# A change to a kernel

A Trainium2 kernel in Tile. Each change is traced through the code before it is run; then its result is given, and at the end why.

## The inputs

From the reference program:

~~~python
D_MODEL = 2048
BATCH = 1
SEQ = 512
DEPTH = 1
POOL_WINDOWS = (2, 4, 8, 16)
POOL_GROUPS = 4
POOL_GROUP_DIM = D_MODEL // 16
POOL_WIDTH = POOL_GROUPS * POOL_GROUP_DIM
GDN_HEAD_DIM = 128
GDN_HEADS = (3 * D_MODEL // 8) // GDN_HEAD_DIM
GDN_WIDTH = GDN_HEADS * GDN_HEAD_DIM
GDN_CONV = 4
GDN_CHUNK = 64
LRU_BLOCK_DIM = 128
LRU_WIDTH = D_MODEL - POOL_WIDTH - GDN_WIDTH
LRU_BLOCKS = LRU_WIDTH // LRU_BLOCK_DIM
LRU_CONV = 4
LRU_C = 8.0
IN_SIZES = (POOL_WIDTH, GDN_WIDTH, GDN_WIDTH, GDN_WIDTH, GDN_WIDTH, GDN_HEADS, GDN_HEADS, LRU_WIDTH, LRU_WIDTH)
IN_COLS = POOL_WIDTH + 4 * GDN_WIDTH + 2 * GDN_HEADS + 2 * LRU_WIDTH
D_FF = 3 * D_MODEL
FFN_CONV = 3
EPS = 1e-6
kernel_name = 'hymba_pool_gdn_rglru_convffn'
_drawn_inputs = setup_inputs
def setup_inputs(seed: int = 0) -> dict:
    key = jax.random.key(seed)
    ks = jax.random.split(key, 24)
    f32 = jnp.float32
    L = DEPTH
    nrm = lambda k, shape, sc: jax.random.normal(k, shape, f32) * sc
    gain = lambda k, shape: 1.0 + 0.02 * jax.random.normal(k, shape, f32)
    dt = jnp.exp(jax.random.uniform(ks[8], (L, GDN_HEADS), f32, np.log(1e-3), np.log(1e-1)))
    a0 = jax.random.uniform(ks[17], (L, LRU_WIDTH), f32, 0.9, 0.999) ** (1.0 / LRU_C)
    return {
        'x': nrm(ks[0], (BATCH, SEQ, D_MODEL), 1.0),
        'norm1_w': gain(ks[1], (L, D_MODEL)),
        'w_in': nrm(ks[2], (L, D_MODEL, IN_COLS), D_MODEL ** -0.5),
        'pool_w': nrm(ks[3], (L, POOL_GROUPS, POOL_GROUP_DIM, POOL_GROUP_DIM), POOL_GROUP_DIM ** -0.5),
        'pool_b': nrm(ks[4], (L, POOL_GROUPS, POOL_GROUP_DIM), 0.01),
        'pool_scale': 0.5 + 0.05 * jax.random.normal(ks[5], (L, POOL_WIDTH), f32),
        'gdn_conv_w': nrm(ks[6], (L, GDN_CONV, 3 * GDN_WIDTH), GDN_CONV ** -0.5),
        'gdn_a_log': jnp.log(jax.random.uniform(ks[7], (L, GDN_HEADS), f32, 1.0, 16.0)),
        'gdn_dt_bias': dt + jnp.log(-jnp.expm1(-dt)),
        'gdn_norm_w': gain(ks[9], (L, GDN_HEAD_DIM)),
        'lru_conv_w': nrm(ks[10], (L, LRU_CONV, LRU_WIDTH), LRU_CONV ** -0.5),
        'lru_conv_b': nrm(ks[11], (L, LRU_WIDTH), 0.01),
        'lru_wa': nrm(ks[12], (L, LRU_BLOCKS, LRU_BLOCK_DIM, LRU_BLOCK_DIM), LRU_BLOCK_DIM ** -0.5),
        'lru_ba': nrm(ks[13], (L, LRU_WIDTH), 0.01),
        'lru_wx': nrm(ks[14], (L, LRU_BLOCKS, LRU_BLOCK_DIM, LRU_BLOCK_DIM), LRU_BLOCK_DIM ** -0.5),
        'lru_bx': nrm(ks[15], (L, LRU_WIDTH), 0.01),
        'lru_lambda': jnp.log(a0 / (1.0 - a0)),
        'w_out': nrm(ks[16], (L, D_MODEL, D_MODEL), D_MODEL ** -0.5),
        'norm2_w': gain(ks[18], (L, D_MODEL)),
        'ffn_up': nrm(ks[19], (L, D_MODEL, 2 * D_FF), D_MODEL ** -0.5),
        'ffn_conv_w': nrm(ks[20], (L, FFN_CONV, D_FF), FFN_CONV ** -0.5),
        'ffn_down': nrm(ks[21], (L, D_FF, D_MODEL), D_FF ** -0.5),
        'final_norm_w': gain(ks[22], (D_MODEL,)),
    }
def setup_inputs(seed=0):
    import zlib
    import numpy as np
    out = dict(_drawn_inputs(seed))
    spreads = {}
    factors = {'norm1_w': 3.662,
     'pool_b': 64.0,
     'gdn_norm_w': 6.837,
     'lru_conv_b': 2.936,
     'lru_ba': 64.0,
     'lru_bx': 64.0,
     'norm2_w': 11.508,
     'final_norm_w': 7.944,
     'pool_scale': 6.437}
    for name, (base, spread) in spreads.items():
        noise = np.random.default_rng([zlib.crc32(name.encode()), seed]).standard_normal(out[name].shape)
        drawn = base * np.exp(spread * noise) if base else spread * noise
        out[name] = __import__('jax').numpy.asarray(drawn.astype(out[name].dtype))
    for name, factor in factors.items():
        out[name] = (out[name] * factor).astype(out[name].dtype)
    return out
~~~

## The kernel

This version passes the check below. Parts that the changes do not touch are left out, as marked.

~~~python
from contextlib import ExitStack
import numpy as np
import concourse.bass as bass
import concourse.tile as tile
from concourse import mybir
F32 = mybir.dt.float32
F32R = mybir.dt.float32r
BF16 = mybir.dt.bfloat16
I32 = mybir.dt.int32
AF = mybir.ActivationFunctionType
ALU = mybir.AluOpType
AX = mybir.AxisListType
PSUM = bass.MemoryType.PSUM
DRAM = bass.MemoryType.DRAM
P = 128
S = 512
D = 2048
KT = D // P
NC = S // P
H = 6
NB = 6
NG = 4
WINS = (2, 4, 8, 16)
NFF = 48
EPS = 1e-6
NT = 11
NW = 4
_W = [("gcw", 72), ("lcw", 24), ("lcb", 6), ("lba", 6), ("lbx", 6), ("lam", 6), ("pb", 4), ("psc", 4),
      ("gnw", 1), ("fcw", 144), ("n2", 16), ("nf", 16)]
COL = {}
_o = 0
for _n, _w in _W:
    COL[_n] = _o
    _o += _w
NPRM = _o
U0, Q0, K0, V0, Z0, A0, XR0, GR0 = 0, 512, 1280, 2048, 2816, 3584, 3596, 4364
COL0 = {"u": U0, "q": Q0, "k": K0, "v": V0, "z": Z0, "xr": XR0, "gr": GR0}
ORDER = []
for _p, _u, _v in ((0, "xr0 gr0", "xr1 gr1 xr2"), (2, "gr2 xr3", "gr3 xr4 gr4"), (4, "xr5 gr5", "")):
    _l = [[(w[:2], int(w[2])) for w in t.split()] for t in (_u, _v)]
    ORDER += [("k", _p), ("k", _p + 1), ("q", _p), ("q", _p + 1)] + _l[0] + [("v", _p), ("v", _p + 1)] + _l[1]
ORDER += [("u", _g) for _g in range(NG)] + [("z", _h) for _h in range(H)]
UNITS = [(_k, _i, COL0[_k] + P * _i) for _k, _i in ORDER]
# ... lines 44 to 51 stand in the diff
INV_WAIT = 22.0
DOWN_GAP = 1.2
ND = 4
NWARM = 14
Y1, Y2, Y3 = 2.2, 2.8, 2.2
MANUAL = {mybir.EngineType.PE, mybir.EngineType.SP}
def bc(ap, n):
    return ap.unsqueeze(2).broadcast_to([ap.shape[0], ap.shape[1], n])
class Body:
    def __init__(self, tc, io):
        self.tc, self.nc, self.io = tc, tc.nc, io
        self.now, self.cos, self.polling = 0.0, [], False
    def spawn(self, gen):
        self.cos.append([self.now, gen])
        self.poll()
    def poll(self):
        if self.polling:
            return
        self.polling = True
        for co in list(self.cos):
            if co[0] <= self.now and co in self.cos:
# ... lines 73 to 91 left out
    def rsqrt(self, out, a, tag, n, iters=3):
# ... lines 93 to 96 left out
        nc.vector.tensor_scalar(y.bitcast(I32), t.bitcast(I32), -1, 0x5F3759DF, op0=ALU.mult, op1=ALU.add)
        for i in range(iters):
            nc.vector.scalar_tensor_tensor(out=t, in0=y, scalar=-0.5, in1=y, op0=ALU.mult, op1=ALU.mult)
            nc.vector.tensor_tensor(out=t, in0=t, in1=a, op=ALU.mult)
            nc.vector.scalar_tensor_tensor(out=out if i == iters - 1 else y, in0=t, scalar=1.5, in1=y,
                                           op0=ALU.add, op1=ALU.mult)
    def softplus(self, pool, out, x, n, tag, sign=1.0):
# ... lines 104 to 111 left out
        nc.vector.tensor_scalar(s, u, 2.0, None, op0=ALU.add)
# ... lines 113 to 116 left out
        for k in (15, 13, 11, 9, 7, 5, 3, 1):
            nc.vector.tensor_tensor(out=u, in0=u, in1=z, op=ALU.mult)
            nc.vector.tensor_scalar(u, u, 1.0 / k, None, op0=ALU.add)
        nc.vector.tensor_tensor(out=u, in0=u, in1=s, op=ALU.mult)
        nc.vector.tensor_scalar(ab, x, sign, 0.0, op0=ALU.mult, op1=ALU.max)
        nc.vector.scalar_tensor_tensor(out=out, in0=u, scalar=2.0, in1=ab, op0=ALU.mult, op1=ALU.add)
    def token_rstd(self, ssum, pool, tag, out):
        nc = self.nc
        n = ssum.shape[1] // P
        pt = self.aux.tile([P, S], F32, tag="aux", name=f"ps_{tag}")
        for c in range(n):
            nc.tensor.matmul(pt[:, c:c + 1], ssum[:, c * P:(c + 1) * P], self.ones[:, 0:1], start=True, stop=True)
            self.now += 0.43
        ms = pool.tile([P, n], F32, tag=f"ms{n}", name=f"ms_{tag}")
        nc.vector.tensor_scalar(ms, pt[:, 0:n], 1.0 / D, EPS, op0=ALU.mult, op1=ALU.add)
# ... lines 132 to 134 left out
        ps = self.aux.tile([P, S], F32, tag="aux", name=f"{tag}_ps")
        for c in range(n):
            self.mm_s(ps[:, c * P:(c + 1) * P], rt[:, c:c + 1].broadcast_to([P, P]), self.ident)
        nc.scalar.copy(out=out, in_=ps[:, 0:n * P])
        self.rtok = rt
    def prep(self, src, name, pre="w"):
        nc = self.nc
        raw = self.wp.tile([P, 1024], F32, tag="raw", name=f"raw_{name}", bufs=3)
        nc.sync.dma_start(out=raw, in_=src)
        pool, n = (self.wp, NW) if pre == "w" else (self.wd, ND)
        hi = pool.tile([P, 1024], F32R, tag=pre + "hi", name=f"hi_{name}", bufs=n)
        lo = pool.tile([P, 1024], F32R, tag=pre + "lo", name=f"lo_{name}", bufs=n)
        nc.scalar.copy(out=hi, in_=raw)
        nc.vector.tensor_tensor(out=lo, in0=raw, in1=hi.bitcast(F32), op=ALU.subtract)
        return hi, lo
    def prep_half(self, src, i, name):
        return self.prep(src[:, 8 * i:8 * i + 8, :].rearrange("p k c -> p (k c)"), f"{name}_{i}")
    def prep_unit(self, src, name):
        return [self.prep_half(src, i, name) for i in range(2)]
    def mm3(self, ps, hi, lo, sl, a, b, start, stop):
        nc = self.nc
        nc.tensor.matmul(ps, hi[:, sl], a, start=start, stop=False)
        nc.tensor.matmul(ps, hi[:, sl], b, start=False, stop=False)
        nc.tensor.matmul(ps, lo[:, sl], a, start=False, stop=stop)
    def gemm(self, units, ah, al, before=None):
        for kt in range(KT):
            if before is not None:
                before(kt)
            sl = slice((kt % 8) * P, (kt % 8) * P + P)
            for ps, wts in units:
                hi, lo = wts[kt // 8]
                self.mm3(ps, hi, lo, sl, ah[kt], al[kt], kt == 0, kt == KT - 1)
                self.step(3 * T_R)
    def prm(self, name, i=0):
        return self.prmt[:, COL[name] + i:COL[name] + i + 1]
    def square_into(self, ssum, x, pool, d, tag, bufs, eng):
        nc = self.nc
        if d == 0:
            nc.scalar.activation(ssum, x, AF.Square)
            return
        sq = pool.tile([P, ssum.shape[1]], F32, tag=tag, name=f"sq{d}", bufs=bufs)
        nc.scalar.activation(sq, x, AF.Square)
        eng.tensor_tensor(out=ssum, in0=ssum, in1=sq, op=ALU.add)
    def split(self, x, n, name, scale=None):
        nc = self.nc
        h = self.ap_.tile([P, S], F32R, tag=f"ah{n}", name=f"{name}h{n}")
        l = self.ap_.tile([P, S], F32R, tag=f"al{n}", name=f"{name}l{n}")
        if scale is None:
            nc.scalar.copy(out=h, in_=x)
            nc.vector.tensor_tensor(out=l, in0=x, in1=h.bitcast(F32), op=ALU.subtract)
        else:
            nc.scalar.activation(h, x, AF.Copy, scale=scale)
            nc.vector.scalar_tensor_tensor(out=l, in0=x, scalar=scale, in1=h.bitcast(F32),
                                           op0=ALU.mult, op1=ALU.subtract)
        return h, l
    def run(self):
        tc, nc, io = self.tc, self.nc, self.io
        with ExitStack() as ctx:
            pool = lambda name, **k: ctx.enter_context(tc.tile_pool(name=name, **k))
            self.cp = cp = pool("const", bufs=1)
            self.sm = pool("small", bufs=1)
            self.wp = pool("wts", bufs=1)
            self.ap_ = pool("acts", bufs=1)
            self.mm = pool("mm", bufs=4, space=PSUM)
            self.aux = pool("aux", bufs=4, space=PSUM)
            self.dr = pool("scratch", bufs=1, space=DRAM)
            ctx.enter_context(tc.manual_schedule(engines=MANUAL))
# ... lines 202 to 207 left out
    def psum(self, name):
        return self.mm.tile([P, S], F32, tag="mm", name=name)
    def auxt(self, name):
        return self.aux.tile([P, NC, P], F32, tag="aux", name=name)
    def tmp(self, name, shape=None, dt=F32):
        return self.tp.tile(shape or [P, S], dt, tag="t", name=name, bufs=NT)
    def parts(self, x, hi, lo):
        self.nc.scalar.copy(out=hi, in_=x)
        self.nc.vector.tensor_tensor(out=lo, in0=x, in1=hi.bitcast(F32), op=ALU.subtract)
    def in_phase(self):
        tc, nc, io = self.tc, self.nc, self.io
        with ExitStack() as ctx:
            pool = lambda name, **k: ctx.enter_context(tc.tile_pool(name=name, **k))
# ... lines 221 to 228 left out
            ah, al = [], []
            wts = {0: [], 1: []}
            wab = self.tmp("wab", [P, KT, 12])
            wab2 = [self.gp.tile([P, 8, P], F32R, tag=("LT", "T")[i], name=f"wab2_{i}", bufs=1) for i in range(2)]
            ssum = self.tmp("ssum1")
# ... lines 234 to 237 left out
            n1 = g1.tile([P, KT], F32, name="n1")
# ... lines 239 to 243 left out
            def x_tile(kt):
                xr = self.tmp(f"xraw{kt}")
                if kt == 0:
                    nc.sync.dma_start(out=wab, in_=io["w_ab"])
                nc.sync.dma_start(out=xr, in_=io["xT"][:, kt, :])
                if kt == 0:
                    nc.sync.dma_start(out=n1, in_=io["n1"])
                    for i, t in enumerate(wab2):
                        nc.scalar.copy(out=t[:, :, 0:12], in_=wab[:, 8 * i:8 * i + 8, :])
                        nc.vector.tensor_tensor(out=t[:, :, 12:24], in0=wab[:, 8 * i:8 * i + 8, :],
                                                in1=t[:, :, 0:12].bitcast(F32), op=ALU.subtract)
                h, l = self.split(xr, kt, "x", n1[:, kt:kt + 1])
                ah.append(h)
                al.append(l)
                self.square_into(ssum, xr, self.tp, kt, "t", NT, nc.gpsimd)
            x_tile(0)
            wts[0].append(self.prep_half(io["w_in"][0], 0, "in0"))
            x_tile(1)
            wts[1].append(self.prep_half(io["w_in"][1], 0, "in1"))
            for kt in range(KT):
                if kt + 2 < KT:
                    x_tile(kt + 2)
                if kt == 4:
                    wts[0].append(self.prep_half(io["w_in"][0], 1, "in0"))
                    wts[1].append(self.prep_half(io["w_in"][1], 1, "in1"))
                if kt == 12:
                    nc.sync.dma_start(out=self.cst, in_=io["cst"])
                    nc.sync.dma_start(out=self.prmt, in_=io["prm"])
                for t, a in enumerate((ah, al)):
                    nc.tensor.matmul(psab, wab2[kt // 8][:, kt % 8, :], a[kt], start=kt == 0 and t == 0,
                                     stop=kt == KT - 1 and t == 1)
                sl = slice((kt % 8) * P, (kt % 8) * P + P)
                for u in range(2):
                    hi, lo = wts[u][kt // 8]
                    self.mm3(first[u], hi, lo, sl, ah[kt], al[kt], kt == 0, kt == KT - 1)
                self.step(8 * T_R)
            del wts[0], wts[1]
            wts[2] = self.prep_unit(io["w_in"][2], "in2")
            wts[3] = self.prep_unit(io["w_in"][3], "in3")
            self.rstd = g1.tile([P, S], F32, name="rstd1b")
            self.rcnt = g1.tile([P, NG, 16], F32, name="rcnt")
            nc.sync.dma_start(out=self.rcnt, in_=io["rcnt"])
            self.spawn(self.gdn_gates(ssum, psab))
# ... lines 287 to 320 left out
    def start(self, n, ps):
        kind, i, _ = UNITS[n]
# ... lines 323 to 350 left out
    def gdn_gates(self, ssum, psab):
        nc, g1, io = self.nc, self.g1, self.io
# ... lines 353 to 358 left out
        nc.scalar.copy(out=abT, in_=psab)
# ... lines 360 to 369 left out
        t3 = lambda nm: g1.tile([P, NC, H], F32, name=nm)
        f2 = lambda t: t.rearrange("p c h -> p (c h)")
        beta, g, x, ea = t3("beta"), t3("g"), t3("gx"), g1.tile([P, 1, H], F32, name="ea")
# ... lines 373 to 397 left out
    def gdn_front(self, kind, h, ps):
# ... lines 399 to 423 left out
        sq = self.tmp(f"sq_{kind}{h}", [P, NC, P])
# ... lines 425 to 437 left out
            at = gp.tile([P, NC, P], F32, tag="at", name=f"at{h}", bufs=2)
# ... lines 439 to 454 left out
        for c in range(NC):
            nc.vector.scalar_tensor_tensor(out=ft[:, c, :], in0=pg[:, c, :], scalar=self.G[:, c, h:h + 1],
                                           in1=self.mask, op0=ALU.subtract, op1=ALU.min)
# ... lines 458 to 464 left out
        nc.scalar.copy(out=kbT, in_=pk)
# ... lines 466 to 475 left out
    def gdn_pair(self, p):
# ... lines 477 to 490 left out
        for j in range(31):
# ... lines 492 to 495 left out
            nc.gpsimd.tensor_tensor(out=tl[:, j + 1:32, 0:j + 1], in0=tl[:, j + 1:32, 0:j + 1], in1=t,
                                    op=ALU.subtract)
# ... lines 498 to 511 left out
        for h in hs:
            s = slice((h % 2) * NC, (h % 2 + 1) * NC)
            self.spawn(self.tri_inverse(h, LT[:, s, :], T[:, s, :], TT[:, s, :]))
    def tri_inverse(self, h, LT, T, TT):
        nc = self.nc
        for lev in (32, 64):
            px = self.auxt(f"ps_x{h}_{lev}")
            for c in range(NC):
                self.mm_s(px[:, c, :], LT[:, c, :], T[:, c, :])
            X = self.tmp(f"X{h}_{lev}", [P, NC, P])
            nc.scalar.copy(out=X, in_=px)
            yield 5.0
            py = self.auxt(f"ps_yt{h}_{lev}")
# ... lines 525 to 536 left out
    def gdn_scan(self, h):
# ... lines 538 to 540 left out
        TT, at, kbT, bv, kd, qT = hd["TT"], hd["at"], hd["kbT"], hd["bv"], hd["kd"], hd["q"]
        o = self.tmp(f"o{h}", [P, NC, P])
        mo = gp.tile([P, NC], F32, tag="mo", name=f"mo{h}", bufs=2)
        sq = self.tmp(f"sqo{h}", [P, NC, P])
        st = None
        small = lambda tag, nm: self.tp.tile([P, P], F32, tag=tag, name=nm, bufs=3 if tag == "st" else 2)
        for c in range(NC):
            if c == 0:
                r = bv[:, 0, :]
            else:
                a = self.auxt(f"ps_s{h}_{c}")
                self.mm_s(a[:, 0, :], kbT[:, c, :], st)
                self.mm_s(a[:, 1, :], qT[:, c * P:(c + 1) * P], st)
                r = small("r", f"r{h}_{c}")
                nc.vector.scalar_tensor_tensor(out=r, in0=a[:, 0, :], scalar=self.neG[:, c, h:h + 1], in1=bv[:, c, :],
                                               op0=ALU.mult, op1=ALU.add)
                o1 = small("o1", f"o1{h}_{c}")
                nc.scalar.activation(o1, a[:, 1, :], AF.Copy, scale=self.eG[:, c, h:h + 1])
                yield Y1
            b = self.auxt(f"ps_v{h}_{c}")
            self.mm_s(b[:, 0, :], TT[:, c, :], r)
            vn = small("vn", f"vn{h}_{c}")
            nc.scalar.copy(out=vn, in_=b[:, 0, :])
            yield Y2
            if c < NC - 1:
                d = self.auxt(f"ps_d{h}_{c}")
                self.mm_s(d[:, 0, :], kd[:, c, :], vn)
                st2 = small("st", f"st{h}_{c}")
                if c == 0:
                    nc.vector.tensor_copy(st2, d[:, 0, :])
                else:
                    nc.vector.scalar_tensor_tensor(out=st2, in0=st, scalar=self.eGl[:, c, h:h + 1], in1=d[:, 0, :],
                                                   op0=ALU.mult, op1=ALU.add)
                st = st2
            po = self.auxt(f"ps_o{h}_{c}")
# ... lines 576 to 578 left out
            else:
                nc.vector.tensor_tensor(out=o[:, c, :], in0=po[:, 0, :], in1=o1, op=ALU.add)
            nc.scalar.activation(sq[:, c, :], o[:, c, :], AF.Square, accum_out=mo[:, c:c + 1])
# ... lines 582 to 586 left out
        nc.vector.tensor_scalar(mo, mo, EPS, None, op0=ALU.add)
# ... lines 588 to 596 left out
        nc.scalar.activation(yt, pt.rearrange("p c d -> p (c d)"), AF.Copy, scale=self.prm("gnw"))
# ... lines 598 to 614 left out
    def lru_front(self, b, ps):
        nc, io = self.nc, self.io
        wl = self.tmp(f"wl{b}", [P, 2, P])
        nc.sync.dma_start(out=wl, in_=io["w_lru"][:, :, b, :])
        x1 = self.evac(ps, f"xr{b}")
        xc = self.tmp(f"xc{b}")
        self.conv(x1, xc, "lcw", b, 4, bias=self.prm("lcb", b))
# ... lines 622 to 627 left out
        for gi, bn in enumerate(("lba", "lbx")):
            pg = self.aux.tile([P, S], F32, tag="aux", name=f"ps_l{b}_{gi}")
            self.mm3(pg, w2[:, 0, :], w2[:, 1, :], slice(gi * P, gi * P + P), xh, xl, True, True)
            self.now += 3 * T_R
            t = self.tmp(f"lg{b}_{gi}")
            nc.scalar.activation(t, pg, AF.Sigmoid, bias=self.prm(bn, b))
            gates.append(t)
# ... lines 635 to 637 left out
        nc.scalar.activation(a, r, AF.Exp, scale=self.sc[:, b:b + 1])
        nc.scalar.activation(r, r, AF.Tanh, scale=self.nsc[:, b:b + 1])
        a2 = self.tmp(f"la2{b}")
        nc.gpsimd.tensor_tensor(out=a2, in0=a, in1=a, op=ALU.mult)
        nc.vector.scalar_tensor_tensor(out=a2, in0=a2, scalar=1.0, in1=r, op0=ALU.add, op1=ALU.mult)
# ... lines 643 to 646 left out
        nc.vector.tensor_tensor_scan(out=hh, data0=a, data1=i, initial=0.0, op0=ALU.mult, op1=ALU.add)
# ... lines 648 to 658 left out
    def pool_mixer(self, g, ps):
# ... lines 660 to 662 left out
        nc.sync.dma_start(out=wp, in_=self.io["w_pool"][:, g, :])
        u = self.evac(ps, f"u{g}")
        s, k = u, 1
        while k < win:
            s2 = self.tmp(f"pl{g}_{k}")
            nc.scalar.copy(out=s2[:, :k], in_=s[:, :k])
            nc.vector.tensor_tensor(out=s2[:, k:], in0=s[:, k:], in1=s[:, :S - k], op=ALU.add)
            s, k = s2, 2 * k
        d = self.tmp(f"pd{g}")
        nc.vector.scalar_tensor_tensor(out=d, in0=s, scalar=1.0 / win, in1=u, op0=ALU.mult, op1=ALU.subtract)
        nc.vector.tensor_tensor(out=d[:, :win], in0=s[:, :win], in1=self.rcnt[:, g, :win], op=ALU.mult)
        nc.vector.tensor_tensor(out=d[:, :win], in0=d[:, :win], in1=u[:, :win], op=ALU.subtract)
        w2 = self.tmp(f"wp2_{g}", [P, 2, P], F32R)
        self.parts(wp, w2[:, 0, :], w2[:, 1, :])
        dh, dl = self.tmp(f"pdh{g}", dt=F32R), self.tmp(f"pdl{g}", dt=F32R)
        self.parts(d, dh, dl)
        yield 9.0
        pp = self.aux.tile([P, S], F32, tag="aux", name=f"ps_p{g}")
        self.mm3(pp, w2[:, 0, :], w2[:, 1, :], slice(0, P), dh, dl, True, True)
        self.now += 3 * T_R
        y = self.gp.tile([P, S], F32, tag=("kT", "ft")[g % 2], name=f"y_pool{g}", bufs=2)
        nc.vector.tensor_scalar(y, pp, self.prm("pb", g), self.prm("psc", g), op0=ALU.add, op1=ALU.mult)
        self.y[g] = y
    def out_phase(self):
        tc, nc, io = self.tc, self.nc, self.io
        with ExitStack() as ctx:
            pool = lambda name, **k: ctx.enter_context(tc.tile_pool(name=name, **k))
            g2 = pool("g2", bufs=1)
            ep = self.ep = pool("ffn", bufs=1)
            def acc_tiles(src, nm):
                acc, acc2 = [], []
                for d in range(0, KT, 2):
                    t = ep.tile([P, 2, S], F32, tag=f"acc{d}", name=f"{nm}{d}")
                    nc.sync.dma_start(out=t, in_=src(d))
# ... lines 697 to 766 stand in the diff
            def load_g(j):
                q = j // G % 2
                raw = ep.tile([P, S], F32, tag=f"ea{2 + j % 2}", name=f"graw{j}")
                nc.sync.dma_start(out=raw, in_=gd[j])
                t = ep.tile([P, 2, S], F32R, tag=("r1", f"ea{j % 2}")[q], name=f"gs{j}", bufs=(2, 1)[q])
                nc.scalar.copy(out=t[:, 0, :], in_=raw)
                nc.vector.tensor_tensor(out=t[:, 1, :], in0=raw, in1=t[:, 0, :].bitcast(F32), op=ALU.subtract)
                gh[j], gl[j] = t[:, 0, :], t[:, 1, :]
            def down_weights(j0, i):
                return [self.prep(io["w_down"][j][:, 1024 * i:1024 * i + 1024], f"d{j}_{i}")
                        for j in range(j0, j0 + G)]
            for j in range(G):
                load_g(j)
            wd = down_weights(0, 0)
            acc, acc2 = acc_tiles(lambda d: x1d[:, d:d + 2, :], "accd")
            for j0 in range(0, NFF - G, G):
                for d in range(KT):
                    if d == 0:
                        nxt = down_weights(j0, 1)
                        for j in range(j0 + G, j0 + 2 * G):
# ... lines 787 to 790 left out
                    ps = self.aux.tile([P, S], F32, tag="aux", name=f"ps_d{j0}_{d}")
                    wsl = slice((d % 8) * P, (d % 8) * P + P)
                    for i in range(G):
                        hi, lo = wd[i]
                        self.mm3(ps, hi, lo, wsl, gh[j0 + i], gl[j0 + i], i == 0, i == G - 1)
                    self.step(3 * G * T_R)
                    nc.vector.tensor_tensor(out=acc[d], in0=acc[d], in1=ps, op=ALU.add)
                wd = nxt
            j0 = NFF - G
            wl = [wd, down_weights(j0, 1)]
            HS = S // 2
            NP, ND_ = (2, 6), 10
            s3 = g2.tile([P, 2, HS], F32, tag="ssum", name="ssum3")
            r3 = g2.tile([P, 2, HS], F32, tag="rstd", name="rstd3")
            pts, norm_row = {}, {}
            AFTER = 9
            def sums(t, parts, last=False):
                first = t not in pts
                if first:
                    pts[t] = self.mm.tile([P, S], F32, tag="mm", name=f"ps_n3_{t}")
                for i, q in enumerate(parts):
                    for c in range(HS // P):
                        nc.tensor.matmul(pts[t][:, c:c + 1], q[:, c * P:(c + 1) * P], self.ones[:, 0:1],
                                         start=first and i == 0 and c == 0, stop=last and i == len(parts) - 1,
                                         skip_group_check=True)
                        self.now += 0.21
            def finish(t, late):
                sl = slice(t * HS, (t + 1) * HS)
                for d in range(ND_, KT):
                    nc.scalar.activation(acc[d][:, sl], acc[d][:, sl], AF.Copy, scale=self.prm("nf", d))
                yield 4.0 if t == 0 else 0.5
                n = HS // P
                sums(t, late[-2:] + [s3[:, t, :]], last=True)
                pt = pts[t]
                ms = g2.tile([P, n], F32, tag=f"ms{n}", name=f"ms3_{t}", bufs=2)
                nc.vector.tensor_scalar(ms, pt[:, 0:n], 1.0 / D, EPS, op0=ALU.mult, op1=ALU.add)
# ... lines 827 to 832 left out
                nc.scalar.copy(out=r3[:, t, :], in_=ps[:, 0:HS])
                norm_row[t] = ps
            def scale(t, e):
                sl = slice(t * HS, (t + 1) * HS)
                a = acc[e][:, sl]
                if e < ND_:
                    nc.vector.scalar_tensor_tensor(out=a, in0=a, scalar=self.prm("nf", e), in1=norm_row[t][:, 0:HS],
                                                   op0=ALU.mult, op1=ALU.mult)
                else:
                    nc.gpsimd.tensor_tensor(out=a, in0=a, in1=r3[:, t, :], op=ALU.mult)
                if e % 2:
                    nc.sync.dma_start(out=io["outT"][:, e - 1:e + 1, sl], in_=acc2[e // 2][:, :, sl])
            for t in range(2):
                sl = slice(t * HS, (t + 1) * HS)
                late, ps8, n8 = [], {}, 8 if t == 0 else 0
                def part(d, i):
                    hi, lo = wl[d // 8][i]
                    wsl = slice((d % 8) * P, (d % 8) * P + P)
                    self.mm3(ps8[d][:, :HS], hi, lo, wsl, gh[j0 + i][:, sl], gl[j0 + i][:, sl], i == 0, i == G - 1)
                    self.step(3 * T_R * HS / S)
                def parts(ds):
                    for d in ds:
                        pl, tag = (self.mm, "mm") if d % 2 else (self.aux, "aux")
                        ps8[d] = pl.tile([P, S], F32, tag=tag, name=f"ps_e{t}_{d}")
                        part(d, 0)
                    for d in ds:
                        for i in range(1, G):
                            part(d, i)
                        a = acc[d][:, sl]
                        nc.vector.tensor_tensor(out=a, in0=a, in1=ps8[d][:, :HS], op=ALU.add)
                        q = self.ap_.tile([P, HS], F32, tag=("ah", "al")[t] + str(d), name=f"sq3_{t}_{d}")
                        if d == 0:
                            nc.scalar.activation(s3[:, t, :], a, AF.Square)
                            continue
                        nc.scalar.activation(q, a, AF.Square)
                        if d < KT - NP[t]:
                            nc.gpsimd.tensor_tensor(out=s3[:, t, :], in0=s3[:, t, :], in1=q, op=ALU.add)
                        else:
                            late.append(q)
                            if len(late) > 2:
                                sums(t, late[-3:-2])
                        if t == 1 and d > AFTER:
                            self.ensure(lambda: 0 in norm_row)
                            scale(0, d - AFTER - 1)
                            if d - AFTER - 1 + ND_ < KT:
                                scale(0, d - AFTER - 1 + ND_)
                if n8:
                    parts(range(n8))
                for d in range(n8, KT):
                    parts([d])
                if t == 1:
                    for e in range(KT - AFTER - 1, ND_):
                        scale(0, e)
                self.spawn(finish(t, late))
            self.ensure(lambda: not self.cos)
# ... lines 888 to 904 stand in the diff
    def block(self, j, f):
        g, i = self.CHAIN[f][1]
        return self.b.io["w_up"][j, g][:, 8 * i:8 * i + 8, :].rearrange("p k c -> p (k c)")
    def load(self, n):
        while self.n_load < min(n, len(self.slots)):
            _, j, f = self.slots[self.n_load]
            self.n_load += 1
            if f in ("b22", "b11", "b21"):
                r = self.CHAIN[f][0]
                tag, bufs = self.TAG[r]
                pool = self.b.wp if tag == "raw" else self.ep
                t = pool.tile([P, 1024], F32, tag=tag, name=f"{r}{j}", bufs=bufs)
                self.nc.sync.dma_start(out=t, in_=self.block(j, f))
                self.raw[j, r] = t
    def split(self, n):
        nc, wp = self.nc, self.b.wp
        while self.n_split < min(n, len(self.slots)):
            _, j, f = self.slots[self.n_split]
            self.n_split += 1
            raw = self.raw[j, self.CHAIN[f][0]]
            hi = wp.tile([P, 1024], F32R, tag="whi", name=f"hi_{f}_{j}", bufs=NW)
            lo = wp.tile([P, 1024], F32R, tag="wlo", name=f"lo_{f}_{j}", bufs=NW)
            nc.scalar.copy(out=hi, in_=raw)
            nc.vector.tensor_tensor(out=lo, in0=raw, in1=hi.bitcast(F32), op=ALU.subtract)
# ... lines 929 to 937 stand in the diff
        first = (j, k) not in self.bank
        if first:
            pool, tag = (b.aux, "aux") if k == "z" else (b.mm, "mm")
            self.bank[j, k] = pool.tile([P, S], F32, tag=tag, name=f"ps_{k}{j}")
        ps = self.bank[j, k][:, 0:HT]
# ... lines 943 to 954 stand in the diff
        x, y, z = (self.bank.get((j, k)) for k in "xyz")
# ... lines 956 to 981 stand in the diff
            h = ep.tile([P, 2, S], F32, tag=f"acc{8 + 2 * (j % 2)}", name=f"h{j}")
            def conv():
                tt(out=h[:, 0, :], in0=gv[:, 0, :], in1=self.rstd, op=ALU.mult)
                b.conv(h[:, 0, :], h[:, 1, :], "fcw", j, 3)
            def gelu():
                nc.scalar.activation(h[:, 1, :], h[:, 1, :], AF.Gelu_apprx_tanh)
            def mul():
                tt(out=gv[:, 1, :], in0=gv[:, 1, :], in1=h[:, 1, :], op=ALU.mult)
                self.gd[j] = b.dr.tile([P, S], F32, name=f"g{j}")
            at(1, conv)
            at(2, gelu)
            at(3, mul)
            at(4, lambda: nc.sync.dma_start(out=self.gd[j], in_=gv[:, 1, :]))
            del self.st[j]
    def run(self):
        n = len(self.slots)
        for self.now in range(n + 5):
            self.load(self.now + self.LEAD + 1)
            self.split(self.now + self.LAG + 1)
            for fn in self.todo.pop(self.now, []):
                fn()
            if self.now < n:
                _, j, f = self.slots[self.now]
# ... lines 1005 to 1007 left out
def _layout(inputs):
    c = np.ascontiguousarray
    a = {k: np.asarray(v) for k, v in inputs.items()}
# ... lines 1011 to 1014 left out
    r["xT"] = c(x.reshape(S, KT, P).transpose(2, 1, 0))
    w = a["w_in"][0].reshape(KT, P, -1)
    r["w_in"] = c(np.stack([w[:, :, c0:c0 + P].transpose(1, 0, 2) for _, _, c0 in UNITS]))
    r["w_ab"] = c(w[:, :, A0:A0 + 12].transpose(1, 0, 2))
    wo = a["w_out"][0].reshape(KT, P, KT, P)[np.array(KORDER)]
    r["w_out"] = c(wo.transpose(2, 1, 0, 3))
    r["w_up"] = c(a["ffn_up"][0].reshape(KT, P, 2, NFF, P).transpose(3, 2, 1, 0, 4))
    r["w_down"] = c(a["ffn_down"][0].reshape(NFF, P, D))
    r["w_lru"] = c(np.stack([a["lru_wa"][0], a["lru_wx"][0]]).transpose(2, 0, 1, 3))
    r["w_pool"] = c(a["pool_w"][0].transpose(1, 0, 2))
    taps = lambda v: v.reshape(v.shape[0], -1, P).transpose(2, 1, 0).reshape(P, -1)
    cols = {"gcw": taps(a["gdn_conv_w"][0]), "lcw": taps(a["lru_conv_w"][0]), "lcb": ch(a["lru_conv_b"][0]),
            "lba": ch(a["lru_ba"][0]), "lbx": ch(a["lru_bx"][0]), "lam": ch(a["lru_lambda"][0]),
            "pb": ch(a["pool_b"][0]), "psc": ch(a["pool_scale"][0]), "gnw": ch(a["gdn_norm_w"][0]),
            "fcw": taps(a["ffn_conv_w"][0]), "n2": ch(a["norm2_w"][0]),
            "nf": ch(a["final_norm_w"])}
    r["n1"] = c(ch(a["norm1_w"][0]))
    r["prm"] = c(np.concatenate([cols[n] for n, _ in _W], axis=1))
    r["hb"] = c(np.stack([a["gdn_a_log"][0], a["gdn_dt_bias"][0]])[None])
    i = np.arange(P)
    up = i[None, :] >= i[:, None]
    r["cst"] = c(np.stack([np.eye(P), up, np.where(up, 0.0, -1e30), np.ones((P, P))]).astype(np.float32)
# ... lines 1037 to 1043 left out
def kernel(**inputs):
# ... lines 1045 to 1047 left out
    arrays, io = {}, {}
    for name, v in _layout(inputs).items():
        arrays[f"in_{name}"] = v
        io[name] = nc.dram_tensor(f"in_{name}", v.shape, mybir.dt.from_np(v.dtype), kind="ExternalInput").ap()
    io["outT"] = nc.dram_tensor("outT", (P, KT, S), F32, kind="ExternalOutput").ap()
    with tile.TileContext(nc, schedule_with_timeline_sim=True) as tc:
        Body(tc, io).run()
# ... lines 1055 to 1057 left out
~~~

## The check

Each version is built for the chip and then run in the instruction-level simulator with its race detector on. The run must end, and the outputs must be finite and agree with the reference within bounds. A version can fail by a data race, a semaphore race, a deadlock, NaN or inf, wrong values, a read of memory that it has not written, or a refusal by the build. The simulator fills memory that was never written with NaN and refuses most reads of bytes that still belong to an earlier tile. Tile gives a tile its slot at its first write; tiles of one tag take their slots in the order in which the code first writes them, while other ready work may be reordered; a deadlock over slots is found when the kernel is built.

## Change 1, to the kernel above

~~~diff
--- before.py
+++ after.py
@@ -44,8 +44,7 @@
 NU = len(UNITS)
 KORDER = [0, 1, 2, 3] + [10 + i for i in range(6)] + [4 + i for i in range(6)]
 HT, HK = S // 2, KT // 2
-FORMS = ["a11", "s3", "s1", "s4", "a12", "s2", "a22"]
-EARLY, LATE = FORMS[:3], FORMS[3:]
+BLOCKS, SUMS = ["a11", "a12", "a22"], ["s3", "s1", "s2", "s4"]
 DORD = [d + 8 * i for d in range(8) for i in range(2)]
 G = 2
 T_R, T_S, T_T = 0.216, 0.218, 0.109
@@ -697,70 +696,130 @@
                     acc2.append(t)
                     acc += [t[:, 0, :], t[:, 1, :]]
                 return acc, acc2
-            acc, acc2 = acc_tiles(lambda d: io["xT"][:, d:d + 2, :], "acc")
+            xp = []
+            for p in range(HK):
+                t = ep.tile([P, 2, S], F32, tag=f"acc{2 * p}", name=f"xp{p}")
+                nc.sync.dma_start(out=t, in_=io["xT"].rearrange("q (i k) s -> q k i s", i=2)[:, p])
+                xp.append(t)
+            acc = lambda d: xp[d % HK][:, d // HK, :]
             x1d = self.dr.tile([P, KT, S], F32, name="x1d")
             ssum = g2.tile([P, S], F32, tag="ssum", name="ssum2")
             rstd = g2.tile([P, S], F32, tag="rstd", name="rstd2")
-            self.forms = {f: [None] * HK for f in FORMS}
-            early = {}
-            def form_tile(f, p):
-                if f in EARLY:
-                    if (f, p // 2) not in early:
-                        early[f, p // 2] = ep.tile([P, 2, 2, HT], F32R, tag=f"ea{EARLY.index(f) * 4 + p // 2}",
-                                                   name=f"fm_{f}_{p // 2}")
-                    return early[f, p // 2][:, p % 2]
-                n = LATE.index(f)
-                return self.ap_.tile([P, 2, HT], F32R, tag=("ah", "al")[n % 2] + str(2 * p + n // 2), name=f"fm_{f}_{p}")
-            def pair_forms(p):
-                xs = ep.tile([P, 2, S], F32, tag="r3", name=f"xs{p}")
+            self.forms = {f: [None] * HK for f in BLOCKS + SUMS}
+            free = [f"{t}{n}" for n in range(KT) for t in ("ah", "al")]
+            tt = nc.vector.tensor_tensor
+            st = {}
+            def act_tile(name, shape):
+                return self.ap_.tile(shape, F32R, tag=free.pop(0), name=name)
+            def sums(p):
+                big = p == HK - 1
+                xs = ep.tile([P, 2, S], F32, tag="acc12" if big else "r3", name=f"xs{p}")
                 for i in range(2):
-                    nc.scalar.activation(xs[:, i, :], acc[p + 8 * i], AF.Copy, scale=self.prm("n2", p + 8 * i))
-                st = ep.tile([P, 4, HT], F32, tag="r1", name=f"st{p}", bufs=2)
+                    nc.scalar.activation(xs[:, i, :], acc(p + 8 * i), AF.Copy, scale=self.prm("n2", p + 8 * i))
+                t = st[p] = ep.tile([P, 4, HT], F32, tag="acc8" if big else "r1", name=f"st{p}", bufs=1 if big else 2)
                 a11, a21, a12, a22 = xs[:, 0, 0:HT], xs[:, 0, HT:S], xs[:, 1, 0:HT], xs[:, 1, HT:S]
-                tt = nc.vector.tensor_tensor
-                tt(out=st[:, 0, :], in0=a11, in1=a21, op=ALU.subtract)
-                tt(out=st[:, 1, :], in0=a21, in1=a22, op=ALU.subtract)
-                tt(out=st[:, 2, :], in0=st[:, 1, :], in1=a11, op=ALU.subtract)
-                tt(out=st[:, 3, :], in0=st[:, 2, :], in1=a12, op=ALU.add)
-                src = {"a11": a11, "s3": st[:, 0, :], "s1": st[:, 1, :], "s2": st[:, 2, :], "s4": st[:, 3, :],
-                       "a12": a12, "a22": a22}
-                for f in FORMS:
-                    t = form_tile(f, p)
-                    nc.scalar.copy(out=t[:, 0, :], in_=src[f])
-                    tt(out=t[:, 1, :], in0=src[f], in1=t[:, 0, :].bitcast(F32), op=ALU.subtract)
-                    self.forms[f][p] = t
+                tt(out=t[:, 1, :], in0=a21, in1=a22, op=ALU.subtract)
+                tt(out=t[:, 2, :], in0=t[:, 1, :], in1=a11, op=ALU.subtract)
+                tt(out=t[:, 3, :], in0=t[:, 2, :], in1=a12, op=ALU.add)
+                tt(out=t[:, 0, :], in0=a11, in1=a21, op=ALU.subtract)
+            def split_sums(p):
+                t = st.pop(p)
+                if p < HK - 2:
+                    fh, fl = (ep.tile([P, 4, HT], F32R, tag=f"ea{2 * p + i}", name=f"fs{i}_{p}") for i in range(2))
+                    nc.scalar.copy(out=fh, in_=t)
+                    tt(out=fl, in0=t, in1=fh.bitcast(F32), op=ALU.subtract)
+                    for i, f in enumerate(SUMS):
+                        self.forms[f][p] = fh[:, i, :], fl[:, i, :]
+                    return
+                for n in range(2):
+                    fh, fl = (act_tile(f"fs{i}_{p}_{n}", [P, 2, HT]) for i in range(2))
+                    nc.scalar.copy(out=fh, in_=t[:, 2 * n:2 * n + 2, :])
+                    tt(out=fl, in0=t[:, 2 * n:2 * n + 2, :], in1=fh.bitcast(F32), op=ALU.subtract)
+                    for i in range(2):
+                        self.forms[SUMS[2 * n + i]][p] = fh[:, i, :], fl[:, i, :]
+            def split_block(x, h, l, d):
+                nc.scalar.activation(h, x, AF.Copy, scale=self.prm("n2", d))
+                nc.vector.scalar_tensor_tensor(out=l, in0=x, scalar=self.prm("n2", d), in1=h.bitcast(F32),
+                                               op0=ALU.mult, op1=ALU.subtract)
+            def first_block(p):
+                t = act_tile(f"fa_{p}", [P, 2, HT])
+                split_block(acc(p)[:, 0:HT], t[:, 0, :], t[:, 1, :], p)
+                self.forms["a11"][p] = t[:, 0, :], t[:, 1, :]
+            def second_blocks(p):
+                h, l = (act_tile(f"fb{i}_{p}", [P, S]) for i in range(2))
+                split_block(acc(p + 8), h, l, p + 8)
+                self.forms["a12"][p] = h[:, 0:HT], l[:, 0:HT]
+                self.forms["a22"][p] = h[:, HT:S], l[:, HT:S]
             def out_done(d, ps):
-                nc.vector.tensor_tensor(out=acc[d], in0=acc[d], in1=ps, op=ALU.add)
+                tt(out=acc(d), in0=acc(d), in1=ps, op=ALU.add)
+                nc.gpsimd.dma_start(out=x1d[:, d, :], in_=acc(d))
+            def squares(d, eng, tag="r1", bufs=2):
                 if d == 0:
-                    nc.scalar.activation(ssum, acc[d], AF.Square)
-                else:
-                    sq = ep.tile([P, S], F32, tag="r1", name=f"sq{d}", bufs=2)
-                    nc.scalar.activation(sq, acc[d], AF.Square)
-                    nc.gpsimd.tensor_tensor(out=ssum, in0=ssum, in1=sq, op=ALU.add)
-                nc.gpsimd.dma_start(out=x1d[:, d, :], in_=acc[d])
-                if d >= 8:
-                    pair_forms(d - 8)
+                    nc.scalar.activation(ssum, acc(d), AF.Square)
+                    return
+                sq = ep.tile([P, S], F32, tag=tag, name=f"sq{d}", bufs=bufs)
+                nc.scalar.activation(sq, acc(d), AF.Square)
+                eng.tensor_tensor(out=ssum, in0=ssum, in1=sq, op=ALU.add)
+            def finished(n, ps):
+                d = DORD[n]
+                out_done(d, ps)
+                squares(d, nc.gpsimd)
+                if d >= HK:
+                    sums(d - HK)
+                    if d - HK < HK - 2:
+                        split_sums(d - HK)
             def norm2():
                 yield 5.0
                 yield from self.token_rstd(ssum, g2, "n2", rstd)
             for n in range(2):
-                out_done(DORD[n], self.first_out[n])
+                finished(n, self.first_out[n])
             wts = self.out_w
+            wts += [[] for _ in range(KT - len(wts))]
+            half = lambda n, i: wts[n].append(self.prep_half(io["w_out"][DORD[n]], i, f"o{n}"))
             for n in range(2, KT - 2):
                 ps = self.psum(f"ps_o{n}")
                 self.gemm([(ps, wts[n])], self.ah, self.al)
-                if n + 2 < KT:
-                    wts.append(self.prep_unit(io["w_out"][DORD[n + 2]], f"o{n + 2}"))
-                out_done(DORD[n], ps)
+                if n + 2 < KT - 2:
+                    half(n + 2, 0)
+                    half(n + 2, 1)
+                elif n + 2 == KT - 2:
+                    half(KT - 2, 0)
+                    half(KT - 1, 0)
+                else:
+                    half(KT - 2, 1)
+                    half(KT - 1, 1)
+                if n < KT - 3:
+                    finished(n, ps)
+            up = UpProjection(self, ep, rstd)
+            ctx.enter_context(tc.manual_schedule(engines={mybir.EngineType.DVE, mybir.EngineType.Activation,
+                                                          mybir.EngineType.Pool}))
+            def during(kt):
+                if kt == 0:
+                    finished(KT - 3, ps)
+                elif kt == 2:
+                    split_sums(HK - 2)
+                elif kt == 3:
+                    up.load(up.LEAD)
+                p = {4: 0, 5: 1, 7: 2, 8: 3, 10: 4, 11: 5, 13: 6}.get(kt)
+                if p is not None:
+                    first_block(p)
+                    second_blocks(p)
+                if kt in (9, 12):
+                    up.split(1 if kt == 9 else 2)
             last = [self.psum(f"ps_o{n}") for n in (KT - 2, KT - 1)]
-            self.gemm([(last[i], wts[KT - 2 + i]) for i in range(2)], self.ah, self.al)
-            up = UpProjection(self, ep, rstd)
-            up.prologue()
+            self.gemm([(last[i], wts[KT - 2 + i]) for i in range(2)], self.ah, self.al, before=during)
             for i in range(2):
                 out_done(DORD[KT - 2 + i], last[i])
-            ctx.enter_context(tc.manual_schedule(engines={mybir.EngineType.DVE, mybir.EngineType.Activation,
-                                                          mybir.EngineType.Pool}))
-            self.spawn(norm2())
+            first_block(HK - 1)
+            up.split(3)
+            sums(HK - 1)
+            split_sums(HK - 1)
+            second_blocks(HK - 1)
+            def last_squares():
+                for i in range(2):
+                    squares(DORD[KT - 2 + i], nc.vector, ("acc10", "acc6")[i], 1)
+                self.spawn(norm2())
+            up.todo[1] = [last_squares]
             gd = up.run()
             self.ensure(lambda: not self.cos)
             gh, gl = {}, {}
@@ -888,17 +947,18 @@
             for e in (0, 1, 10, 2, 3, 11, 4, 5, 12, 6, 7, 13, 8, 9, 14, 15):
                 scale(1, e)
 class UpProjection:
-    SLOT = {"b22": 0, "b11": 2, "t3": 4, "t1": 6, "t2": 8, "b21": 10, "t4": 12}
+    SLOT = {"b11": 0, "t1": 3, "b22": 4, "b21": 5, "t2": 6, "t3": 8, "t4": 9}
     ACT_FORM = {"b22": "s4", "b11": "a11", "t3": "s3", "t1": "s1", "t2": "s2", "b21": "a12", "t4": "a22"}
-    CHAIN = {"b11": ("ra", (0, 0)), "t1": ("ra", (1, 0)), "b22": ("rb", (1, 1)), "t3": ("rb", (1, 0)),
-             "t2": ("rb", (0, 0)), "t4": ("rb", (0, 1)), "b21": ("rc", (0, 1))}
-    NEXT = {"b11": "t1", "b22": "t3", "t3": "t2", "t2": "t4"}
-    TAG = {"ra": ("r1", 2), "rb": ("raw", 3), "rc": ("r3", 1)}
-    BANK = {"b22": "z", "t1": "z", "b11": "x", "b21": "x", "t3": "y", "t2": "y", "t4": "y"}
+    CHAIN = {"b11": ("ra", (0, 0)), "t1": ("ra", (1, 0)), "t2": ("ra", (1, 1)), "t4": ("ra", (0, 1)),
+             "b22": ("rb", (1, 1)), "t3": ("rb", (1, 0)), "b21": ("rc", (0, 1))}
+    NEXT = {"b11": "t1", "t1": "t2", "t2": "t4", "b22": "t3"}
+    TAG = {"ra": ("raw", 3), "rb": ("r1", 2), "rc": ("r3", 1)}
+    BANK = {"b22": "z", "t1": "z", "b11": "x", "b21": "x", "t2": "y", "t3": "y", "t4": "y"}
     LAG, LEAD = 3, 7
     def __init__(self, body, ep, rstd):
         self.b, self.nc, self.ep, self.rstd = body, body.nc, ep, rstd
-        self.slots = sorted(((7 * j + o, j, f) for j in range(NFF) for f, o in self.SLOT.items()))
+        self.slots = sorted(((1 if (j, f) == (1, "b11") else 7 * j + o, j, f)
+                             for j in range(NFF) for f, o in self.SLOT.items()))
         self.raw, self.parts, self.bank, self.st = {}, {}, {}, {}
         self.todo, self.gd = {}, {}
         self.n_load = self.n_split = 0
@@ -929,9 +989,6 @@
             self.parts[j, f] = hi, lo
             if f in self.NEXT:
                 nc.gpsimd.dma_start(out=raw, in_=self.block(j, self.NEXT[f]), accum_op=ALU.add)
-    def prologue(self):
-        self.load(self.LEAD)
-        self.split(self.LAG)
     def product(self, j, f):
         nc, b = self.nc, self.b
         k = self.BANK[f]
@@ -943,12 +1000,12 @@
         hi, lo = self.parts.pop((j, f))
         for kt in range(HK):
             sl = slice(kt * P, kt * P + P)
-            t = b.forms[self.ACT_FORM[f]][kt]
+            ta, tb = b.forms[self.ACT_FORM[f]][kt]
             st, en = first and kt == 0, kt == HK - 1
             mm = lambda w, x, s, e: nc.tensor.matmul(ps, w[:, sl], x, start=s, stop=e, skip_group_check=True)
-            mm(hi, t[:, 0, :], st, False)
-            mm(hi, t[:, 1, :], False, False)
-            mm(lo, t[:, 0, :], False, en)
+            mm(hi, ta, st, False)
+            mm(hi, tb, False, False)
+            mm(lo, ta, False, en)
         b.step(8 * 0.36)
     def stage(self, j, f):
         nc, ep, b = self.nc, self.ep, self.b
@@ -956,26 +1013,25 @@
         ps = lambda t: t[:, 0:HT]
         tt = nc.vector.tensor_tensor
         at = lambda d, fn: self.todo.setdefault(self.now + d, []).append(fn)
-        if f == "b22":
+        if f == "b11":
             e = ep.tile([P, 4, HT], F32, tag=f"acc{2 * (j % 2)}", name=f"e{j}")
-            self.st[j] = {"z3": e[:, 0, :], "p1": e[:, 1, :], "y7": e[:, 2, :], "u3": e[:, 3, :]}
-            nc.scalar.copy(out=e[:, 0, :], in_=ps(z))
+            self.st[j] = {"p1": e[:, 0, :], "z1": e[:, 1, :], "v": e[:, 2, :], "u3": e[:, 3, :]}
+            nc.scalar.copy(out=e[:, 0, :], in_=ps(x))
             return
         s = self.st[j]
-        if f == "b11":
-            nc.scalar.copy(out=s["p1"], in_=ps(x))
+        if f == "t1":
+            nc.scalar.copy(out=s["z1"], in_=ps(z))
+        elif f == "b21":
+            s["gv"] = ep.tile([P, 2, S], F32, tag=f"acc{4 + 2 * (j % 2)}", name=f"gv{j}")
+            nc.scalar.copy(out=s["gv"][:, 0, 0:HT], in_=ps(x))
+        elif f == "t2":
+            tt(out=s["v"], in0=s["p1"], in1=ps(y), op=ALU.add)
+            tt(out=s["gv"][:, 1, 0:HT], in0=ps(z), in1=s["v"], op=ALU.subtract)
         elif f == "t3":
-            nc.scalar.copy(out=s["y7"], in_=ps(y))
-        elif f == "t2":
-            gv = s["gv"] = ep.tile([P, 2, S], F32, tag=f"acc{4 + 2 * (j % 2)}", name=f"gv{j}")
+            gv = s["gv"]
             tt(out=s["u3"], in0=s["p1"], in1=ps(y), op=ALU.add)
-            tt(out=s["z3"], in0=s["z3"], in1=s["u3"], op=ALU.add)
-            tt(out=s["y7"], in0=s["u3"], in1=s["y7"], op=ALU.subtract)
-            tt(out=gv[:, 1, HT:S], in0=ps(z), in1=s["z3"], op=ALU.subtract)
-            tt(out=gv[:, 1, 0:HT], in0=ps(z), in1=s["y7"], op=ALU.subtract)
+            tt(out=gv[:, 1, HT:S], in0=s["z1"], in1=s["u3"], op=ALU.subtract)
             at(1, lambda: tt(out=gv[:, 1, :], in0=gv[:, 1, :], in1=self.rstd, op=ALU.mult))
-        elif f == "b21":
-            nc.scalar.copy(out=s["gv"][:, 0, 0:HT], in_=ps(x))
         elif f == "t4":
             gv = s["gv"]
             tt(out=gv[:, 0, HT:S], in0=s["p1"], in1=ps(y), op=ALU.add)
~~~

### Trace

**Step 1, the hunks.**
- Constants: `FORMS/EARLY/LATE` become `BLOCKS` and `SUMS`.
- out_phase: x arrives as `xp[p]` (tags acc0..acc14). Forms use tags ea0..11 and ah/al through `free`. The last gemm takes hook `during`, manual scheduling starts earlier, weight halves are interleaved, and the last squares move to `up.todo[1]` (tags acc10, acc6).
- UpProjection tables: new slot order, chains, raw tags (ra in raw, rb in r1), and a special key for (1, b11).
- `prologue` goes; `product` takes pairs; `stage` has new algebra on e (acc0/2) and gv (acc4/6).

**Step 2, x layout.** `"q (i k) s -> q k i s", i=2)[:, p]` gives [P,2,S] with d = 8i+p. `acc(d)` reads `xp[d % HK][:, d // HK]`: d=0 is xp0 row 0, d=9 is xp1 row 1, d=15 is xp7 row 1. These agree. `acc` and `sums` are rebound later in the function. Could a closure see the wrong binding? Every call, `last_squares` included, runs before `up.run()` returns, and the rebinding comes after it.

**Step 3, coverage.** DORD = 0,8,1,9,...,6,14,7,15. `finished` runs for n=0,1, then 2..12, then 13 in `during(0)`, where `ps` is still unit 13's bank. Units 14 and 15 get `out_done` after the gemm and their squares in `last_squares`. `split_sums` runs at once for p=0..5, for p=6 at kt 2, for p=7 after the gemm. `first_block` and `second_blocks` cover 0..6 in the hook and 7 afterwards. Each form has all eight entries before product 0.

**Step 4, weight halves.** The old code appended at n=2 for unit 4, so `out_w` holds four entries. `wts[kt // 8]` finds both halves. NW=4: after gemm 12, unit 13 holds two and the new pair takes unit 12's slots; after 13 the rest. `up.split(1)` at kt 9 and `split(2)` at kt 12 need two slots; (14,0) and (15,0) are last read at kt 7. `split(3)` comes after the gemm. There is no slot cycle.

**Step 5, the act tags.** Does a form overwrite an operand still needed? `free` has 32 names: 4 for p=6 sums, 21 for seven block triples, 1, 4 and 2 for p=7, total 32, exactly. At kt 2: ah0, al0, ah1, al1. kt 4: ah2, al2, ah3. kt 5: up to al4. kt 7: up to ah6. kt 8: al7. kt 10: ah9. kt 11: al10. kt 13: ah12. Each index is below the current kt. The lines which give `self.ah` its tags are left out; under another order the writer would wait on later matmuls, and those matmuls need only weights already prepared, so no cycle forms. Each shape is 2 KiB, as [P,S] is.

**Step 6, other tags.** ea0..ea11 hold [P,4,HT], 4 KiB, like the earlier [P,2,2,HT]. xs7 takes acc12 (xp6, last read in `second_blocks(6)` at kt 13); st7 takes acc8 (xp4, last read at kt 10). sq7 takes acc10 (xp5, kt 11) and sq15 takes acc6 (xp3, kt 8). The next owners of acc8, acc10 and acc6 are h0, h1 and gv1, all first written later: idx 8, idx 15, idx 10. `up.load(7)` at kt 3 needs r1 and r3; st6 is split at kt 2 and xs6 is consumed at kt 0.

**Step 7, slot order.** Keys modulo 7 are 0,3,4,5,6,1,2, all distinct. The list is 0 b11/0, 1 b11/1, 2 t1/0, 3 b22/0, 4 b21/0, 5 t2/0, 6 t3/0, 7 t4/0, 8 t1/1, 9 b22/1, 10 b21/1, 11 t2/1, 12 b11/2, 13 t3/1, 14 t4/1. Later index = key − 2, but key − 3 for the last two products. A middle j: ra loads at 7j−9 and its last split is at 7j+4, a span of 13, so two live in three buffers. rb: 7j−5 to 7j+3, two buffers suffice. rc: 7j−4 to 7j, one buffer suffices. Start: ra2 loads at now 5, ra0's last split is at now 4. rc1 loads at now 3, rc0 splits at now 1. The last t4 is at n−1 and its store at n+3, inside `range(n + 5)`.

**Step 8, chains.** ra: b11; +b12 = t1; +b22 = t2; +b21 = t4. rb: b22; +b12 = t3. The old chain gave t2 = b22+b12+b11, t4 = that + b21: the same sums. Each accumulate is issued after the hi/lo reads of the raw tile, and the next split reads after it in program order, so tracked dependencies hold; the Trainium skill's DMA page demands such a completion wait, and Tile generates the semaphores.

**Step 9, algebra.** With s1=a21−a22, s2=s1−a11, s3=a11−a21, s4=s2+a12:
- C12 = s1t1 + s4b22 − p1 − s2t2. New: z after t1 and b22, minus v = p1 + y. Equal.
- C22 = s1t1 − (p1+s2t2+s3t3). New: z1 − u3. z1 is copied at t1, before b22 adds. Equal.
- C21 = p1 + s2t2 + s3t3 + a22t4: y after t4. C11 = x after b21. Equal.

Check C22 on b11: s1 − a11 − s2 = 0; on b12: s1 − s2 − s3 = a21; on b22: −s2−s3 = −(a21−a22−a21) = a22. Correct. SUMS indexes match: t[:,0]=s3, 1=s1, 2=s2, 3=s4, for both split forms.

**Step 10, PSUM.** `start` is true only at the first product of each bank, z now at t1, y at t2. Later products add because their bits stay set, as the Trainium skill's PSUM page describes; no other group opens in that bank. The z1 copy sits between two writes of z, ordered by tracked reads and writes. Every DVE instruction has one PSUM input at most. mm holds x and y of neighbouring j: at idx 12, y1 and x2. gv is created at b21 (idx 4), before t2 writes it.

**Step 11, rstd.** Is `self.rstd` read before the coroutine writes it? Before: spawned ahead of idx 0, read at now 6, six steps of 2.88. Now: spawned at now 1 before product 1, read at now 7 (t3 at idx 6, plus 1), products 1..6, again six steps, 17.28. The count is unchanged. The ssum addition on DVE precedes the spawn.

**Step 12, manual order.** Every engine now follows program order from before the last gemm. All slot releases found above lie earlier in that order than the claims, so that order is itself a valid execution.

**Step 13, weighing.** No fault was found. The riskiest new access is the form writes into ah/al tags under the running gemm, closed by the `{4: 0, 5: 1, 7: 2, ...}` schedule staying behind kt. The next is rstd's timing, equal to the earlier margin. The forecast is a pass.

Verdict before the run: it passes the check (chance of passing: 88 in 100).

### Result

The version passed the check.

## Why change 1 passed

A near version deadlocked:

~~~text
DeadlockException: Deadlock detected!
Tile sq15_6465 (needed by I-6466, InstActivation from kernel.py::761) is waiting for a slot of tag 'acc14' of pool 'ffn' (bufs=1); all of that tag's slots are held by xp7_5334.
Tile rb2_6746 (needed by I-6747, InstDMACopy from kernel.py::977) is waiting for a slot of tag 'r1' of pool 'ffn' (bufs=2); all of that tag's slots are held by rb0_6253, rb1_6495.
If the tiles on a line above must be live at the same time, raise bufs= for their tag or give some of them another tag.
  line 1109, in kernel: with tile.TileContext(nc, schedule_with_timeline_sim=True) as tc:
~~~

From that version to this one:

~~~diff
--- before.py
+++ after.py
@@ -775,5 +775,5 @@
                 finished(n, self.first_out[n])
             wts = self.out_w
-            wts += [[], []] * 7
+            wts += [[] for _ in range(KT - len(wts))]
             half = lambda n, i: wts[n].append(self.prep_half(io["w_out"][DORD[n]], i, f"o{n}"))
             for n in range(2, KT - 2):
@@ -818,5 +818,5 @@
             def last_squares():
                 for i in range(2):
-                    squares(DORD[KT - 2 + i], nc.vector, ("acc10", "acc14")[i], 1)
+                    squares(DORD[KT - 2 + i], nc.vector, ("acc10", "acc6")[i], 1)
                 self.spawn(norm2())
             up.todo[1] = [last_squares]
~~~

The tight place is the scratch tile for the last two squares. DORD ends 7, 15, so `last_squares` squares rows that both lie in xp7, whose tag is acc14. `("acc10", "acc6")[i]` puts sq7 over xp5 and sq15 over xp3. Their last block splits are issued at kt 11 and kt 8, and every reader of both holders, on Activation, DVE and the Pool queue, comes earlier in the program order that these engines follow.

The near version gave sq15 the tag acc14. Its activation reads `acc(15)`, row 1 of xp7, so it needs the slot of its own input. The message names this: sq15 waits, xp7 holds. The rule follows from the message and the code: with bufs=1, a tile cannot start while its slot's holder still has a reader in that same instruction. The rb2 line is likely a consequence, since the splits that release rb0 stand behind sq15 on Activation.

The other differing line, `[[], []] * 7`, repeats two list objects. Unit 6 would then append to unit 4's list, and `wts[kt // 8]` would still pick unit 4's halves. The message names no weight tag, so it is not the reported cause; wrong values from it are likely, not run. The comprehension creates a separate list for each unit.

On a chip. No chip run of this version is shown, and a pass in the simulator leaves that open.

The trace in hindsight. The forecast was right. Step 6 decided it: it placed sq7 over xp5 (kt 11) and sq15 over xp3 (kt 8), both dead by then. Step 4 counted the halves but never asked whether the lists in `wts` are distinct objects, which the comprehension secures. Step 5 rested on left-out lines for the tags of `self.ah`. Its fallback that no cycle forms has support in the printed code, because all halves of units 14 and 15 are prepared before the last gemm. Step 12, which puts every release earlier than its claim, holds for the act tags only if the tags of `self.ah` follow kt; the printed lines do not show that. The pass shows that no deadlock arises in this build, and it bears out step 11's rstd order in the simulator.

To carry over. When a scratch tile is moved onto a single-buffer tag under a manual schedule, check that the tag's holder is not an input of the very instruction that first writes the scratch, and that its other readers come earlier. When append is replaced by prefilled lists, check that each entry is its own object.
